# A change to a kernel

A Trainium2 kernel in Tile. Each change is traced through the code before it is run; then its result is given, and at the end why.

## The inputs

From the reference program:

~~~python
D_MODEL = 1024
BATCH = 1
SEQ = 512
DEPTH = 1
CHUNK = 64
N_HEADS = 16
N_KV_HEADS = 4
HEAD_DIM = 64
WINDOW = 128
WINDOW_CHUNKS = WINDOW // CHUNK
N_BUCKETS = 32
MAX_DISTANCE = 128
LRU_WIDTH = D_MODEL
LRU_BLOCKS = 16
LRU_BLOCK = LRU_WIDTH // LRU_BLOCKS
CONV_WIDTH = 4
LRU_C = 8.0
D_FF = 2816
RMS_EPS = 1e-6
Q_W = N_HEADS * HEAD_DIM
KV_W = N_KV_HEADS * HEAD_DIM
IN_W = Q_W + 2 * KV_W + 2 * LRU_WIDTH
N_BRANCHES = 2
NEG_INF = -1e30
kernel_name = "hybrid_rglru_swa_sink_macaron"
_drawn_inputs = setup_inputs
def setup_inputs(seed: int = 0) -> dict:
    key = jax.random.key(seed)
    ks = jax.random.split(key, 32)
    f32 = jnp.float32
    L, D = DEPTH, D_MODEL
    def nrm(k, shape, scale):
        return jax.random.normal(k, shape, f32) * scale
    def gain(k):
        return 1.0 + 0.05 * jax.random.normal(k, (L, D), f32)
    a0 = jax.random.uniform(ks[10], (L, LRU_WIDTH), f32, 0.9, 0.999)
    return {
        "x": jax.random.normal(ks[0], (BATCH, SEQ, D), f32),
        "ffn1_pre_g": gain(ks[1]),
        "ffn1_w1": nrm(ks[2], (L, D, D_FF), D ** -0.5),
        "ffn1_w3": nrm(ks[3], (L, D, D_FF), D ** -0.5),
        "ffn1_w2": nrm(ks[4], (L, D_FF, D), D_FF ** -0.5),
        "ffn1_post_g": gain(ks[5]),
        "mix_pre_g": gain(ks[6]),
        "w_in": nrm(ks[7], (L, D, IN_W), D ** -0.5),
        "conv_w": nrm(ks[8], (L, CONV_WIDTH, LRU_WIDTH), CONV_WIDTH ** -0.5),
        "conv_b": nrm(ks[9], (L, LRU_WIDTH), 0.02),
        "rg_a_w": nrm(ks[11], (L, LRU_BLOCKS, LRU_BLOCK, LRU_BLOCK), LRU_BLOCK ** -0.5),
        "rg_a_b": nrm(ks[12], (L, LRU_WIDTH), 0.1),
        "rg_x_w": nrm(ks[13], (L, LRU_BLOCKS, LRU_BLOCK, LRU_BLOCK), LRU_BLOCK ** -0.5),
        "rg_x_b": nrm(ks[14], (L, LRU_WIDTH), 0.1),
        "lru_lambda": jnp.log(a0) - jnp.log1p(-a0),
        "w_lru_out": nrm(ks[15], (L, LRU_WIDTH, D), LRU_WIDTH ** -0.5),
        "attn_sinks": nrm(ks[16], (L, N_HEADS), 0.5),
        "rel_bias": nrm(ks[17], (N_BUCKETS, N_HEADS), 0.5),
        "w_attn_out": nrm(ks[18], (L, Q_W, D), Q_W ** -0.5),
        "w_gate": nrm(ks[19], (L, D, N_BRANCHES * D), D ** -0.5),
        "b_gate": nrm(ks[20], (L, N_BRANCHES * D), 0.1),
        "w_o": nrm(ks[21], (L, D, D), D ** -0.5),
        "mix_post_g": gain(ks[22]),
        "ffn2_pre_g": gain(ks[23]),
        "ffn2_w1": nrm(ks[24], (L, D, D_FF), D ** -0.5),
        "ffn2_w3": nrm(ks[25], (L, D, D_FF), D ** -0.5),
        "ffn2_w2": nrm(ks[26], (L, D_FF, D), D_FF ** -0.5),
        "ffn2_post_g": gain(ks[27]),
    }
def setup_inputs(seed=0):
    import zlib
    import numpy as np
    out = dict(_drawn_inputs(seed))
    spreads = {}
    factors = {'rg_a_b': 3.773, 'attn_sinks': 8.0, 'ffn2_post_g': 3.935}
    for name, (base, spread) in spreads.items():
        noise = np.random.default_rng([zlib.crc32(name.encode()), seed]).standard_normal(out[name].shape)
        drawn = base * np.exp(spread * noise) if base else spread * noise
        out[name] = __import__('jax').numpy.asarray(drawn.astype(out[name].dtype))
    for name, factor in factors.items():
        out[name] = (out[name] * factor).astype(out[name].dtype)
    return out
~~~

## The kernel

This version passes the check below.

~~~python
from contextlib import ExitStack
import numpy as np
import concourse.bass as bass
import concourse.tile as tile
from concourse import mybir
from concourse._compat import with_exitstack
from concourse.masks import make_identity
F32 = mybir.dt.float32
F32R = mybir.dt.float32r
AF = mybir.ActivationFunctionType
ALU = mybir.AluOpType
P = 128
SEQ = 512
D = 1024
KT = D // P
D_FF = 2816
FT = D_FF // P
NT = SEQ // P
N_HEADS = 16
N_KV = 4
HD = 64
N_BUCKETS = 32
EPS = 1e-6
NEG = -1e30
NREL = 383
V_CW, V_CB, V_BA, V_BX, V_LAM, V_BG, V_G1, V_SINK, V_N = 0, 32, 40, 48, 56, 64, 80, 88, 104
def _onehot():
    oh = np.zeros((N_BUCKETS, NREL + 1), np.float32)
    for c in range(NREL):
        rel = c - 255
        n = abs(rel)
        if n < 8:
            b = n
        else:
            b = 8
            while b < 15 and n * n >= 64 << (b - 7):
                b += 1
        oh[b + (16 if rel > 0 else 0), c] = 1.0
    return oh
@with_exitstack
def hybrid_layer(ctx: ExitStack, tc: tile.TileContext, a: dict, out: bass.AP):
    nc = tc.nc
    act, dve, pool, pe, sp = nc.scalar, nc.vector, nc.gpsimd, nc.tensor, nc.sync
    cp = ctx.enter_context(tc.tile_pool(name="cp", bufs=1))
    sm = ctx.enter_context(tc.tile_pool(name="sm", bufs=4))
    sb = ctx.enter_context(tc.tile_pool(name="sb", bufs=NSLOT))
    pp = ctx.enter_context(tc.tile_pool(name="pp", bufs=8, space=bass.MemoryType.PSUM))
    uid = [0]
    def slot(shape, dt=F32, name="s"):
        uid[0] += 1
        return sb.tile(shape, dt, tag="slot", name=f"{name}_{uid[0]}")
    def bank(name="ps"):
        uid[0] += 1
        return pp.tile([P, 512], F32, tag="ps", name=f"{name}_{uid[0]}")
    def small(w, name="m", bufs=4):
        uid[0] += 1
        return sm.tile([P, w], F32, tag=f"sm{w}", name=f"{name}_{uid[0]}", bufs={1: 11, 4: 12}.get(w, bufs))
    def f32(ap):
        return ap.bitcast(F32)
    ident = cp.tile([P, P], F32, name="ident")
    vec = cp.tile([P, V_N], F32, name="vec")
    chalf = cp.tile([P, KT], F32, name="chalf")
    cneg = cp.tile([P, KT], F32, name="cneg")
    bhalf = cp.tile([P, 4 * KT + 8], F32, name="bhalf")
    bxh = cp.tile([P, 2, KT], F32, name="bxh")
    cp.tile([P, 176], F32, name="gap")
    sm.tile([P, 256], F32, name="gap2", bufs=1)
    uT = cp.tile([P, 2, KT, SEQ], F32R, name="uT")
    h = {}
    h_scr = tc.dram_tile([NT, P, D], F32, name="h_scr")
    def h_load(src):
        for t in range(NT):
            h[t] = slot([P, D], name="h")
            sp.dma_start(out=h[t], in_=src[t])
    order = []
    def want(name, n):
        order.extend((name, i) for i in range(n))
    paired = set()
    def want_ffn(na, nb, n):
        for i in range(n):
            order.extend([(na, i), (nb, i)])
        for i in range(n, FT, 2):
            paired.update(range(len(order), len(order) + 4))
            order.extend([(na, i), (na, i + 1), (nb, i), (nb, i + 1)])
    want_ffn("w1a", "w3a", NC1)
    want("w2a", FT)
    order += [("xr", i) for i in range(8)]
    order += [("wg", i) for i in range(8)]
    order += [("wk", 0), ("wk", 1), ("wv", 0), ("wv", 1)]
    order += [("wq", 0), ("wq", 1)]
    order += [("xg", i) for i in range(8)]
    att_units = [("lru", 0), ("wq", 2), ("wq", 3), ("lru", 1), ("wq", 4), ("wq", 5), ("lru", 2), ("lru", 3)]
    att_units += [("wq", 6), ("lru", 4), ("wq", 7), ("lru", 5), ("lru", 6), ("lru", 7)]
    att_units += [("wg", i) for i in range(8, 16)]
    order += att_units
    order += [("wao", i) for i in range(8)]
    want("wo", 8)
    want_ffn("w1b", "w3b", NC2)
    want("w2b", FT)
    st = {"dma": 0, "split": 0, "get": 0}
    raws, pairs = {}, {}
    loaded = set()
    def dma_one(k):
        if k not in loaded:
            nm, i = order[k]
            raws[k] = slot([P, D], name=f"raw_{nm}{i}")
            sp.dma_start(out=raws[k], in_=a[nm][i * P : (i + 1) * P, :])
            loaded.add(k)
    def dma_to(n):
        while st["dma"] < min(n, len(order)):
            dma_one(st["dma"])
            st["dma"] += 1
    def split_to(n):
        while st["split"] < min(n, len(order)) and st["split"] not in paired:
            k = st["split"]
            dma_to(k + 1)
            r = raws.pop(k)
            hi = slot([P, D], F32R, name="whi")
            lo = slot([P, D], F32R, name="wlo")
            act.activation(hi, r, AF.Copy)
            dve.tensor_tensor(out=lo, in0=r, in1=f32(hi), op=ALU.subtract)
            pairs[k] = (hi, lo)
            st["split"] += 1
    def get(nm, i, ahead=2, rawahead=3):
        k = st["get"]
        assert order[k] == (nm, i), (order[k], nm, i)
        dma_to(k + 1 + ahead)
        split_to(k + 1 + ahead)
        dma_to(st["split"] + rawahead)
        st["get"] += 1
        return pairs.pop(k)
    due = []
    now = [0]
    def later(n, fn, rank=1):
        uid[0] += 1
        due.append((now[0] + n, rank, uid[0], fn))
    def point(flush=False):
        now[0] += 1
        while True:
            first = min((d[0] for d in due), default=None)
            if first is None or (first > now[0] and not flush):
                return
            item = min(d for d in due if d[0] == first) if flush else min((d for d in due if d[0] <= now[0]), key=lambda d: d[1:])
            due.remove(item)
            item[3]()
    def split2(hi, lo, src):
        act.activation(hi, src, AF.Copy)
        dve.tensor_tensor(out=lo, in0=src, in1=f32(hi), op=ALU.subtract)
    def mm_feat(ps, w, c0=0, c1=SEQ, xh=None, xl=None):
        wh, wl = w
        for k in range(KT):
            s = slice(k * P, (k + 1) * P)
            h_ = uT[:, 0, k, c0:c1] if xh is None else xh[k][:, c0:c1]
            l_ = uT[:, 1, k, c0:c1] if xl is None else xl[k][:, c0:c1]
            pe.matmul(ps[:, c0:c1], wh[:, s], h_, start=k == 0, stop=False)
            pe.matmul(ps[:, c0:c1], wl[:, s], h_, start=False, stop=False)
            pe.matmul(ps[:, c0:c1], wh[:, s], l_, start=False, stop=k == KT - 1)
            if c1 - c0 == SEQ and k % 4 == 3:
                point()
    def unit(nm, i, **kw):
        w = get(nm, i)
        ps = bank("f")
        mm_feat(ps, w, **kw)
        return ps
    def mm_tok(acc, x, t, w, first, last, ns=(0, 1)):
        wh, wl = w
        c = slice(t * P, (t + 1) * P)
        for n in ns:
            s = slice(n * 512, (n + 1) * 512)
            pe.matmul(acc[n], x[:, 0, c], wh[:, s], start=first, stop=False)
            pe.matmul(acc[n], x[:, 0, c], wl[:, s], start=False, stop=False)
            pe.matmul(acc[n], x[:, 1, c], wh[:, s], start=False, stop=last)
    def rstd_of(ssq, scale=1.0, during=lambda q: None):
        n = ssq.shape[-1]
        w = 1 if n == 2 else n
        v, q, r, e, r2 = (small(w, x) for x in ("v", "q", "r", "e", "r2"))
        if n == 2:
            dve.tensor_scalar(out=v, in0=ssq[:, 0:1], scalar1=ssq[:, 1:2], scalar2=D * EPS, op0=ALU.add, op1=ALU.add)
        else:
            dve.tensor_scalar(out=v, in0=ssq, scalar1=D * EPS, scalar2=None, op0=ALU.add)
        act.activation(q, v, AF.Sqrt)
        during(q)
        dve.reciprocal(r, q)
        if w == 1:
            dve.scalar_tensor_tensor(out=e, in0=r, scalar=v, in1=r, op0=ALU.mult, op1=ALU.mult)
        else:
            dve.tensor_tensor(out=e, in0=r, in1=r, op=ALU.mult)
            dve.tensor_tensor(out=e, in0=e, in1=v, op=ALU.mult)
        s = scale * D**0.5
        dve.tensor_scalar(out=e, in0=e, scalar1=-0.5 * s, scalar2=1.5 * s, op0=ALU.mult, op1=ALU.add)
        dve.tensor_tensor(out=r2, in0=r, in1=e, op=ALU.mult)
        return r2
    def bcast(name):
        t = slot([P, D], name=f"bc_{name}")
        src = a[name]
        pool.dma_start(out=t, in_=bass.AP(tensor=src.tensor, offset=src.offset, ap=[[0, P], [1, D]]))
        return t
    def post_norm(acc, t, gpost, scale, dst, after=None):
        ss = small(2, "ss")
        fg = slot([P, D], name="fg")
        junk = slot([P, D], name="junk")
        cs = [slice(n * 512, (n + 1) * 512) for n in range(2)]
        for n, c in enumerate(cs):
            act.activation(junk[:, c], acc[n], AF.Square, accum_out=ss[:, n : n + 1])
        dve.tensor_tensor(out=fg[:, cs[0]], in0=acc[0], in1=gpost[:, cs[0]], op=ALU.mult)
        r = rstd_of(ss, scale, lambda q: dve.tensor_tensor(out=fg[:, cs[1]], in0=acc[1], in1=gpost[:, cs[1]], op=ALU.mult))
        for n in range(2):
            c = slice(n * 512, (n + 1) * 512)
            dve.scalar_tensor_tensor(out=dst[:, c], in0=fg[:, c], scalar=r, in1=h[t][:, c], op0=ALU.mult, op1=ALU.add)
            if after:
                after(n, c)
    def norms(acc, t, gpost, scale, gpre, spill):
        hg = slot([P, D], name="hg")
        junk = slot([P, D], name="junk")
        ss = small(2, "ss")
        def half(n, c):
            act.activation(junk[:, c], h[t][:, c], AF.Square, accum_out=ss[:, n : n + 1])
            dve.tensor_tensor(out=hg[:, c], in0=h[t][:, c], in1=gpre[:, c], op=ALU.mult)
        post_norm(acc, t, gpost, scale, h[t], half)
        if spill:
            sp.dma_start(out=h_scr[t], in_=h.pop(t))
        r = rstd_of(ss)
        dve.tensor_scalar(out=hg[:, :512], in0=hg[:, :512], scalar1=r, scalar2=None, op0=ALU.mult)
        act.activation(hg[:, 512:], hg[:, 512:], AF.Copy, scale=r)
        return hg
    def transpose_mm(hg):
        banks = []
        for half in range(2):
            ps = bank("tr")
            for k in range(4):
                kk = half * 4 + k
                pe.transpose(ps[:, k * P : (k + 1) * P], hg[:, kk * P : (kk + 1) * P], ident)
            banks.append(ps)
        return banks
    def transpose_out(banks, t, xf=None):
        c = slice(t * P, (t + 1) * P)
        for half, ps in enumerate(banks):
            ks = slice(half * 4, half * 4 + 4)
            v = ps.rearrange("p (k c) -> p k c", k=4)
            act.activation(uT[:, 0, ks, c], v, AF.Copy)
            dve.tensor_tensor(out=uT[:, 1, ks, c], in0=v, in1=f32(uT[:, 0, ks, c]), op=ALU.subtract)
        if xf:
            transpose_xf(banks, t, xf)
    def transpose_xf(banks, t, xf):
        for half, ps in enumerate(banks):
            v = ps.rearrange("p (k c) -> p k c", k=4)
            act.activation(xf[half, t // 2][:, :, (t % 2) * P : (t % 2 + 1) * P], v, AF.Copy)
    def tok_gemm(nm, xs, n, R, gpost_name, scale, gpre_name, first, x_to=None, xf=None, spill=False):
        F = n - R
        acc = {}
        w = {}
        def accs(t):
            if t not in acc:
                acc[t] = [bank("acc"), bank("acc")]
            return acc[t]
        pre = min(2, F)
        x_to = x_to or (lambda k: None)
        for k in range(pre):
            x_to(k + 1)
            w[k] = get(nm, k, ahead=pre - k + 1)
        if pre:
            for tt in ((0, 1), (2, 3)):
                for k in range(pre):
                    for t in tt:
                        mm_tok(accs(t), xs[k], t, w[k], k == 0, False)
                        if t % 2:
                            point()
        for k in range(pre, F):
            x_to(k + 2)
            w[k] = get(nm, k, ahead=2 + (R - 2) * (k + 1) // F)
            for t in range(NT):
                mm_tok(accs(t), xs[k], t, w[k], k == 0, False)
                if t % 2:
                    point()
        point(True)
        for k in range(F, n):
            x_to(k + 1)
            w[k] = get(nm, k, ahead=max(0, n - 1 - k), rawahead=2)
        gpost = bcast(gpost_name)
        gpre = bcast(gpre_name) if gpre_name else None
        us, trs = {}, {}
        split_to(st["get"] + len(first))
        dma_to(st["split"] + 2)
        for t in range(NT):
            for ns in ((0,), (1,)):
                for k in range(F, n):
                    mm_tok(accs(t), xs[k], t, w[k], k == 0, k == n - 1, ns)
            if not gpre_name:
                o = slot([P, D], name="o")
                def store(nn, c, t=t, o=o):
                    sp.dma_start(out=out[t * P : (t + 1) * P, c], in_=o[:, c])
                post_norm(acc[t], t, gpost, scale, o, store)
                continue
            if t == NT - 1:
                break
            if t >= 1:
                trs[t - 1] = transpose_mm(us[t - 1])
            if t == NT - 2:
                transpose_out(trs[t - 1], t - 1)
            us[t] = norms(acc[t], t, gpost, scale, gpre, spill)
            if t == NT - 2 and xf:
                transpose_xf(trs[t - 1], t - 1, xf)
            elif t == 1:
                transpose_out(trs[t - 1], t - 1, xf)
        if not gpre_name:
            return
        t = NT - 1
        ws, bs = [], []
        for i, key in enumerate(first):
            ws.append(get(*key, ahead=len(first) - 1 - i, rawahead=2))
            bs.append(bank("f"))
            if i == len(first) - 1:
                trs[t] = transpose_mm(us[t])
                transpose_out(trs[t], t)
                if xf:
                    transpose_xf(trs[t - 1], t - 1, xf)
                    transpose_xf(trs[t], t, xf)
            mm_feat(bs[i], ws[i], 0, 256)
            if i == 0:
                trs[t - 1] = transpose_mm(us[t - 1])
                us[t] = norms(acc[t], t, gpost, scale, gpre, spill)
                transpose_out(trs[t - 1], t - 1)
        get_ahead()
        for w_, b in zip(ws, bs):
            mm_feat(b, w_, 256, 512)
        return bs
    def get_ahead():
        split_to(st["get"] + 2)
        dma_to(st["split"] + 3)
    def silu_mul(ps1, ps3, R=None):
        t = slot([P, 2, SEQ], name="sw")
        if R is None:
            act.activation(t[:, 0, :], ps1, AF.Silu)
            dve.tensor_tensor(out=t[:, 1, :], in0=ps3, in1=t[:, 0, :], op=ALU.mult)
        else:
            dve.tensor_tensor(out=t[:, 0, :], in0=ps1, in1=R, op=ALU.mult)
            dve.tensor_tensor(out=t[:, 1, :], in0=ps3, in1=R, op=ALU.mult)
            act.activation(t[:, 0, :], t[:, 0, :], AF.Silu)
            dve.tensor_tensor(out=t[:, 1, :], in0=t[:, 1, :], in1=t[:, 0, :], op=ALU.mult)
        return t[:, 1, :]
    class Hidden:
        def __init__(self):
            self.f, self.t, self.done = [], {}, 0
        def to(self, n):
            while self.done < min(n, len(self.f)):
                hT = slot([P, 2, SEQ], F32R, name="hT")
                split2(hT[:, 0, :], hT[:, 1, :], self.f[self.done])
                self.f[self.done] = None
                self.t[self.done] = hT
                self.done += 1
        def __getitem__(self, k):
            return self.t[k]
    QH = 4 * P
    def mm_s(wa, x, ps, more=False):
        wh, wl = wa
        for k in range(4):
            s = slice(k * P, (k + 1) * P)
            xh, xl = x(0, k), x(1, k)
            first = k == 0 and not more
            pe.matmul(ps, wh[:, s], xh, start=first, stop=False, skip_group_check=True)
            pe.matmul(ps, wl[:, s], xh, start=False, stop=False, skip_group_check=True)
            pe.matmul(ps, wh[:, s], xl, start=False, stop=k == 3, skip_group_check=True)
        point()
    class Pairs:
        def __init__(self, na, nb, f0, X, hid):
            self.jobs = [(nm, f) for f in range(f0, FT, 2) for nm in (na, nb)]
            self.na, self.X, self.hid = na, X, hid
            self.k0 = order.index((na, f0))
            self.w, self.c1, self.ready = {}, {}, set()
        def raws(self, m):
            k = self.k0 + 2 * len(self.jobs)
            dma_to(min(self.k0 + 2 * m + 2, k) + max(0, m + 1 - len(self.jobs)))
        def prep(self, m, i, eng=None):
            if m >= len(self.jobs) or (m, i) in self.ready:
                return
            self.ready.add((m, i))
            k = self.k0 + 2 * m
            if i == 0:
                if k not in loaded or k + 1 not in loaded:
                    self.raws(m)
                s12, s34 = slot([P, 2 * QH], name="S12"), slot([P, 2 * QH], name="S34")
                self.w[m] = {"r": (raws.pop(k), raws.pop(k + 1)), "s": (s12, s34)}
            W = self.w[m]
            (ra, rb), (s12, s34) = W["r"], W["s"]
            a11, a12, a21, a22 = ra[:, :QH], ra[:, QH:], rb[:, :QH], rb[:, QH:]
            def both(src, w=2 * QH):
                hi = slot([P, w], F32R, name="whi")
                lo = slot([P, w], F32R, name="wlo")
                split2(hi, lo, src)
                return hi, lo
            def halves(p, a, b):
                W[a] = p[0][:, :QH], p[1][:, :QH]
                W[b] = p[0][:, QH:], p[1][:, QH:]
            if i == 0:
                e = eng or pool
                e.tensor_tensor(out=s12[:, :QH], in0=a21, in1=a22, op=ALU.add)
                e.tensor_tensor(out=s12[:, QH:], in0=s12[:, :QH], in1=a11, op=ALU.subtract)
                e.tensor_tensor(out=s34[:, QH:], in0=a12, in1=s12[:, QH:], op=ALU.subtract)
                e.tensor_tensor(out=s34[:, :QH], in0=a11, in1=a21, op=ALU.subtract)
            elif i == 1:
                halves(both(ra), "a11", "a12")
            elif i == 2:
                halves(both(s12), "s1", "s2")
            elif i == 3:
                halves(both(s34), "s3", "s4")
            elif i == 4:
                t = slot([P, 2, QH], F32R, name="w22")
                split2(t[:, 0, :], t[:, 1, :], a22)
                W["a22"] = t[:, 0, :], t[:, 1, :]
                del W["r"], W["s"]
        def run(self, tail, hooks={}):
            X = self.X
            assert st["get"] == st["split"] == self.k0, (st, self.k0)
            st["get"] = st["split"] = self.k0 + 2 * len(self.jobs)
            last = lambda: None
            for n, (nm, f) in enumerate(self.jobs):
                W = self.w.pop(n)
                first = nm == self.na
                tmp = slot([P, 4, 256], name="ct")
                q1, q5, u, v = (tmp[:, i, :] for i in range(4))
                c = slot([P, 2, SEQ], name="cc")
                if first:
                    self.c1[f] = c
                bu, bx, bc = (bank("c")[:, :256] for _ in range(3))
                at = lambda i: [f() for f in hooks.get((n, i), ())]
                mm_s(W["a11"], X["b11"], bu)
                act.activation(q1, bu, AF.Copy)
                at(1)
                mm_s(W["s1"], X["t1"], bx)
                act.activation(q5, bx, AF.Copy)
                at(2)
                last()
                self.prep(n + 1, 1)
                mm_s(W["s2"], X["t2"], bu, True)
                del W["s1"], W["s2"]
                act.activation(u, bu, AF.Copy)
                at(3)
                if n == len(self.jobs) - 1:
                    tail()
                self.prep(n + 1, 2)
                def c11():
                    mm_s(W["a12"], X["b21"], bc)
                    del W["a11"], W["a12"]
                    dve.tensor_tensor(out=c[:, 0, :256], in0=bc, in1=q1, op=ALU.add)
                if n < len(self.jobs) - 1:
                    c11()
                mm_s(W["s4"], X["b22"], bx, True)
                dve.tensor_tensor(out=c[:, 0, 256:], in0=bx, in1=u, op=ALU.add)
                self.prep(n + 1, 3)
                mm_s(W["s3"], X["t3"], bu, True)
                del W["s3"], W["s4"]
                act.activation(v, bu, AF.Copy)
                dve.tensor_tensor(out=c[:, 1, 256:], in0=v, in1=q5, op=ALU.add)
                if n == len(self.jobs) - 1:
                    c11()
                if not first:
                    c1 = self.c1[f]
                    dve.tensor_tensor(out=c1[:, 0, :], in0=c1[:, 0, :], in1=c[:, 0, :], op=ALU.mult)
                    dve.tensor_tensor(out=c1[:, 1, 256:], in0=c1[:, 1, 256:], in1=c[:, 1, 256:], op=ALU.mult)
                self.prep(n + 1, 4)
                self.prep(n + 2, 0)
                self.raws(n + 3)
                def last(W=W, bu=bu, c=c, f=f, first=first):
                    mm_s(W.pop("a22"), X["t4"], bu, True)
                    if first:
                        act.activation(c[:, 1, :256], bu, AF.Silu)
                        act.activation(c[:, 0, :], c[:, 0, :], AF.Silu)
                        act.activation(c[:, 1, 256:], c[:, 1, 256:], AF.Silu)
                    else:
                        c1 = self.c1.pop(f)
                        dve.tensor_tensor(out=c1[:, 1, :256], in0=bu, in1=c1[:, 1, :256], op=ALU.mult)
                        self.hid.f += [c1[:, 0, :], c1[:, 1, :]]
            last()
    NS = 3
    raw3 = [slot([P, D], name="raw_first") for _ in range(NS)]
    pair3 = [(slot([P, D], F32R, name="whi"), slot([P, D], F32R, name="wlo")) for _ in range(NS)]
    st["dma"] = st["split"] = st["get"] = NS
    xts = [slot([P, 2, SEQ], name="xt") for _ in range(KT // 2)]
    def load_x(k, q=sp):
        q.dma_start(out=xts[k // 2][:, k % 2, :], in_=a["xT"][k * P : (k + 1) * P, :])
    def load_w(u, kp):
        nm, i = order[u]
        c = slice(kp * 2 * P, (kp + 1) * 2 * P)
        sp.dma_start(out=raw3[u][:, c], in_=a[nm][i * P : (i + 1) * P, c])
    warm = slot([P, 512], F32R, name="warm")
    dve.memset(f32(warm), 0.0)
    psw = bank("w")
    for _ in range(WARM):
        pe.matmul(psw, warm[:, :P], warm, start=True, stop=True)
    load_x(0, act)
    tiny = small(4, "tiny")
    dve.memset(tiny, 1.0)
    act.activation(tiny, tiny, AF.Sqrt)
    sp.dma_start(out=vec, in_=a["vec"])
    for kp in range(KT // 2):
        load_w(0, kp)
        if kp:
            load_x(2 * kp)
        load_w(1, kp)
        load_w(2, kp)
        load_x(2 * kp + 1)
    dma_to(NS + 2)
    h_load([a["x"][t * P : (t + 1) * P, :] for t in range(NT)])
    hid, X1 = Hidden(), {}
    pairs_a = Pairs("w1a", "w3a", NC1, X1, hid)
    dma_one(pairs_a.k0)
    dma_one(pairs_a.k0 + 1)
    make_identity(nc, ident)
    ones = slot([P, P], name="ones")
    pool.memset(ones, 1.0)
    oh = slot([N_BUCKETS, NREL + 1 + N_HEADS], name="oh")
    pool.dma_start(out=oh[:, : NREL + 1], in_=a["onehot"])
    pool.dma_start(out=oh[:, NREL + 1 :], in_=a["rel_bias"])
    ps = [bank("f") for _ in range(NS)]
    def split_first(u, kp):
        c = slice(kp * 2 * P, (kp + 1) * 2 * P)
        hi, lo = pair3[u]
        split2(hi[:, c], lo[:, c], raw3[u][:, c])
    for k in range(KT):
        if k % 2 == 0:
            split_first(0, k // 2)
        g = vec[:, V_G1 + k : V_G1 + k + 1]
        xk = xts[k // 2][:, k % 2, :]
        act.activation(uT[:, 0, k, :], xk, AF.Copy, scale=g)
        dve.scalar_tensor_tensor(out=uT[:, 1, k, :], in0=xk, scalar=g, in1=f32(uT[:, 0, k, :]), op0=ALU.mult, op1=ALU.subtract)
        if k % 2 == 0:
            split_first(1, k // 2)
            split_first(2, k // 2)
        s_ = slice(k * P, (k + 1) * P)
        for (hi, lo), p_ in zip(pair3, ps):
            pe.matmul(p_, hi[:, s_], uT[:, 0, k, :], start=k == 0, stop=False)
            pe.matmul(p_, lo[:, s_], uT[:, 0, k, :], start=False, stop=False)
            pe.matmul(p_, hi[:, s_], uT[:, 1, k, :], start=False, stop=k == KT - 1)
    del raw3, pair3, hi, lo
    split_to(NS + 2)
    s4 = small(NT, "s4")
    for t in range(NT):
        junk = slot([P, D], name="junk")
        act.activation(junk, h[t], AF.Square, accum_out=s4[:, t : t + 1])
    r = rstd_of(s4, during=lambda q: act.activation(tiny, q, AF.Silu))
    dgs = slot([P, NT, P], name="dgs")
    for t in range(NT):
        dve.tensor_scalar(out=dgs[:, t, :], in0=ident, scalar1=r[:, t : t + 1], scalar2=None, op0=ALU.mult)
    pairs_a.prep(0, 0, dve)
    ps.append(unit("w3a", 1))
    pse = bank("e")
    pe.matmul(pse[:N_HEADS, : NREL + 1], oh[:, NREL + 1 :], oh[:, : NREL + 1], start=True, stop=True)
    erow = slot([N_HEADS, NREL + 1], name="erow")
    act.activation(erow, pse[:N_HEADS, : NREL + 1], AF.Copy)
    scr = tc.dram_tile([N_HEADS, P, NREL], F32, name="bias_scr")
    ev = erow[:, :NREL]
    pool.dma_start(out=scr, in_=bass.AP(tensor=ev.tensor, offset=ev.offset, ap=[ev.ap[0], [0, P], ev.ap[1]]))
    Rb = slot([P, SEQ], name="Rb")
    psr = bank("r")
    for t in range(NT):
        pe.matmul(psr[:, t * P : (t + 1) * P], ones, dgs[:, t, :], start=True, stop=True)
    act.activation(Rb, psr, AF.Copy)
    pairs_a.prep(0, 1)
    hid.f += [silu_mul(ps[0], ps[1], Rb), silu_mul(ps[2], ps[3], Rb)]
    pairs_a.prep(0, 2)
    later(1, lambda: pairs_a.prep(0, 3))
    later(2, lambda: pairs_a.prep(0, 4))
    def softplus():
        lam = vec[:, V_LAM : V_LAM + KT]
        z = [small(KT, "z", 5) for _ in range(5)]
        act.activation(z[0], lam, AF.Abs)
        act.activation(z[1], z[0], AF.Exp, scale=-1.0)
        dve.tensor_scalar(out=z[2], in0=z[1], scalar1=2.0, scalar2=None, op0=ALU.add)
        dve.reciprocal(z[2], z[2])
        dve.tensor_tensor(out=z[1], in0=z[1], in1=z[2], op=ALU.mult)
        dve.tensor_tensor(out=z[2], in0=z[1], in1=z[1], op=ALU.mult)
        dve.tensor_scalar(out=z[3], in0=z[2], scalar1=1.0 / 17, scalar2=1.0 / 15, op0=ALU.mult, op1=ALU.add)
        for c in (13, 11, 9, 7, 5, 3, 1):
            dve.tensor_tensor(out=z[3], in0=z[3], in1=z[2], op=ALU.mult)
            dve.tensor_scalar(out=z[3], in0=z[3], scalar1=1.0 / c, scalar2=None, op0=ALU.add)
        dve.tensor_tensor(out=z[3], in0=z[3], in1=z[1], op=ALU.mult)
        dve.tensor_scalar(out=z[4], in0=lam, scalar1=-1.0, scalar2=0.0, op0=ALU.mult, op1=ALU.max)
        dve.scalar_tensor_tensor(out=z[3], in0=z[3], scalar=2.0, in1=z[4], op0=ALU.mult, op1=ALU.add)
        dve.tensor_scalar(out=chalf, in0=z[3], scalar1=2.0, scalar2=None, op0=ALU.mult)
        dve.tensor_scalar(out=cneg, in0=z[3], scalar1=-4.0, scalar2=None, op0=ALU.mult)
        dve.tensor_scalar(out=bhalf, in0=vec[:, V_BA : V_BG + 16], scalar1=0.5, scalar2=None, op0=ALU.mult)
        for par in range(2):
            for r0 in (0, 64):
                dve.tensor_scalar(
                    out=bxh[r0 : r0 + 64, par, :], in0=vec[64 * par : 64 * par + 64, V_BX : V_BX + KT],
                    scalar1=0.5, scalar2=None, op0=ALU.mult)
    def swiglu_units(na, nb, f0, f1, hid, R=None):
        for f in range(f0, f1):
            p1, p3 = unit(na, f), unit(nb, f)
            later(1, lambda p1=p1, p3=p3: hid.f.append(silu_mul(p1, p3, R)))
    def uview(hh, th):
        return lambda e, k: uT[:, e, 4 * hh + k, th * 256 : th * 256 + 256]
    def pair_view(p):
        return lambda e, k: p[e][:, k, :]
    def sums(xf):
        t = [slot([P, 4, 256], name="T") for _ in range(4)]
        pool.tensor_tensor(out=t[2], in0=xf[1, 1], in1=xf[0, 1], op=ALU.subtract)
        dve.tensor_tensor(out=t[0], in0=xf[0, 1], in1=xf[0, 0], op=ALU.subtract)
        dve.tensor_tensor(out=t[1], in0=xf[1, 1], in1=t[0], op=ALU.subtract)
        dve.tensor_tensor(out=t[3], in0=xf[1, 0], in1=t[1], op=ALU.subtract)
        return t
    def to_slots(src):
        p = slot([P, 4, 256], F32R, name="Xh"), slot([P, 4, 256], F32R, name="Xl")
        split2(p[0], p[1], src)
        return pair_view(p)
    def to_uT(src, hh, th):
        v = [uT[:, e, 4 * hh : 4 * hh + 4, th * 256 : th * 256 + 256] for e in range(2)]
        split2(v[0], v[1], src)
        return uview(hh, th)
    xn, tn = {(hh, th): slot([P, 4, 256], name="xn") for hh in range(2) for th in range(2)}, []
    def norm_x(k):
        for th in range(2):
            c = slice(th * 256, th * 256 + 256)
            dve.scalar_tensor_tensor(
                out=xn[k // 4, th][:, k % 4, :], in0=xts[k // 2][:, k % 2, c],
                scalar=vec[:, V_G1 + k : V_G1 + k + 1], in1=Rb[:, c], op0=ALU.mult, op1=ALU.mult)
    for k in range(KT):
        later(2 + k // 2, lambda k=k: norm_x(k))
    later(6, lambda: xts.clear())
    later(6, lambda: tn.extend(sums(xn)))
    later(7, lambda: X1.update(b11=to_slots(xn[0, 0])))
    later(9, lambda: X1.update(t1=to_slots(tn[0])))
    later(11, lambda: X1.update(t2=to_slots(tn[1])))
    end = 2 * 2 * (NC1 - 2)
    for i, at_ in enumerate((end - 5, end - 2, end - 1)):
        later(at_, lambda i=i: pairs_a.prep(1, i))
    swiglu_units("w1a", "w3a", 2, NC1, hid, Rb)
    point(True)
    X1["b21"] = to_uT(xn[1, 0], 1, 0)
    late = {
        (0, 1): [lambda: X1.update(b22=to_uT(xn[1, 1], 1, 1))],
        (0, 2): [lambda: X1.update(t3=to_uT(tn[2], 0, 1))],
        (0, 3): [lambda: X1.update(t4=to_uT(tn[3], 0, 0)), tn.clear, xn.clear],
    }
    def w2_ahead():
        hid.to(1)
        split_to(st["split"] + 1)
        hid.to(2)
        split_to(st["split"] + 1)
    pairs_a.run(w2_ahead, late)
    X1 = pairs_a = late = None
    later(10, softplus)
    bs = tok_gemm("w2a", hid, FT, RF, "ffn1_post_g", 0.5, "mix_pre_g", [("xr", i) for i in range(4)], hid.to, spill=True)
    hid = None
    def rg_load():
        r = slot([P, KT, P], name="rgraw")
        for nm, cs in (("rg_a_w", (0, 64)), ("rg_x_w", (64, 0))):
            v = a[nm].rearrange("(i two) p q -> two p i q", two=2)
            for par, c in enumerate(cs):
                pool.dma_start(out=r[64 * par : 64 * par + 64, :, c : c + 64], in_=v[par])
        hi = slot([P, KT, P], F32R, name="rghi")
        lo = slot([P, KT, P], F32R, name="rglo")
        act.activation(hi, r, AF.Copy)
        dve.tensor_tensor(out=lo, in0=r, in1=f32(hi), op=ALU.subtract)
        return hi, lo
    rgw = rg_load()
    def vcol(base, i):
        return vec[:, base + i : base + i + 1]
    def hcol(base, i):
        return bhalf[:, base - V_BA + i : base - V_BA + i + 1]
    def conv(ps, i):
        s0 = slot([P, 2, SEQ], name="xc_t")
        lru[i] = s0
        xc = s0[:, 0, :]
        act.activation(xc, ps, AF.Identity, scale=vcol(V_CW, 24 + i), bias=vcol(V_CB, i))
        for sh in (1, 2, 3):
            dve.scalar_tensor_tensor(
                out=xc[:, sh:], in0=ps[:, : SEQ - sh], scalar=vcol(V_CW, 8 * (3 - sh) + i),
                in1=xc[:, sh:], op0=ALU.mult, op1=ALU.add)
    def rg_gates(i):
        s0 = lru[i]
        s1 = slot([P, 2, SEQ], name="ig_e")
        lru[i] = (s0, s1)
        xs = slot([P, 2, SEQ], F32R, name="xcs")
        xc, t, ig = s0[:, 0, :], s0[:, 1, :], s1[:, 0, :]
        split2(xs[:, 0, :], xs[:, 1, :], xc)
        def products():
            ps = bank("r"), bank("i")
            for n, (w, x) in enumerate(((0, 0), (1, 0), (0, 1))):
                for p_, r_ in zip(ps, (slice(0, 64), slice(64, P))):
                    pe.matmul(p_, rgw[w][r_, i, :], xs[r_, x, :], start=n == 0, stop=n == 2)
            def gates():
                lo_, up = slice(0, 64), slice(64, P)
                for p_, r_ in zip(ps, (lo_, up)):
                    act.activation(t[r_], p_[r_], AF.Tanh, scale=0.5, bias=hcol(V_BA, i)[r_])
                for par, (p_, r_, o_) in enumerate(((ps[0], up, lo_), (ps[1], lo_, up))):
                    act.activation(ig[o_], p_[r_], AF.Tanh, scale=0.5, bias=bxh[r_, par, i : i + 1])
                dve.scalar_tensor_tensor(out=ig, in0=ig, scalar=1.0, in1=xc, op0=ALU.add, op1=ALU.mult)
            later(1, gates, 2)
        later(RG_LAG, products)
    def rg_decay(i):
        s0, s1 = lru[i]
        t, ig, e = s0[:, 1, :], s1[:, 0, :], s1[:, 1, :]
        act.activation(e, t, AF.Exp, scale=cneg[:, i : i + 1], bias=cneg[:, i : i + 1])
        act.activation(t, t, AF.Tanh, scale=chalf[:, i : i + 1], bias=chalf[:, i : i + 1])
        def factors():
            dve.scalar_tensor_tensor(out=ig, in0=e, scalar=1.0, in1=ig, op0=ALU.add, op1=ALU.mult)
            dve.scalar_tensor_tensor(out=e, in0=e, scalar=1.0, in1=t, op0=ALU.add, op1=ALU.mult)
            dve.tensor_scalar(out=e, in0=e, scalar1=-1.0, scalar2=1.0, op0=ALU.mult, op1=ALU.add)
        later(1, factors, 3)
    def rg_scan(i):
        s0, s1 = lru[i]
        t, ig, a_ = s0[:, 1, :], s1[:, 0, :], s1[:, 1, :]
        act.activation(t, t, AF.Sqrt, scale=0.25)
        def scan():
            dve.tensor_tensor(out=ig, in0=t, in1=ig, op=ALU.mult)
            dve.tensor_tensor_scan(t, a_, ig, 0.0, op0=ALU.mult, op1=ALU.add)
            lru[i] = s0
        later(SCAN_LAG[i], scan, 3)
    lru = {}
    for i, p in enumerate(CONV_AT):
        later(p, lambda i=i: conv(xr_ps[i], i))
    for i, p in enumerate(RG_AT):
        later(p, lambda i=i: rg_gates(i))
    for i in range(8):
        later(DECAY_AT[i], lambda i=i: rg_decay(i), 3)
        later(SCAN_AT[i], lambda i=i: rg_scan(i), 3)
    xr_ps = dict(enumerate(bs))
    for i in range(4, 8):
        xr_ps[i] = unit("xr", i)
    gz = {}
    def gate_out(i, ps):
        if i % 2 == 0:
            gz[i // 2] = slot([P, 2, SEQ], name="g")
        act.activation(gz[i // 2][:, i % 2, :], ps, AF.Tanh, scale=0.5, bias=hcol(V_BG, i))
    for i in range(8):
        ps = unit("wg", i)
        later(1, lambda i=i, ps=ps: gate_out(i, ps))
    KS = {}
    def k_out(i, ps):
        ks = {r0: slot([P, 2, SEQ], F32R, name="KS") for r0 in (0, 64)}
        for r0, k_ in ks.items():
            act.activation(k_[0:64, 0, :], ps[r0 : r0 + 64, :], AF.Copy)
            act.activation(k_[64:128, 0, :], ps[r0 : r0 + 64, :], AF.Copy)
        for r0, k_ in ks.items():
            dve.tensor_tensor(out=k_[r0 : r0 + 64, 1, :], in0=ps[r0 : r0 + 64, :], in1=f32(k_[r0 : r0 + 64, 0, :]), op=ALU.subtract)
        for r0, k_ in ks.items():
            o0 = 64 - r0
            act.activation(k_[o0 : o0 + 64, 1, :], f32(k_[r0 : r0 + 64, 1, :]), AF.Copy)
            KS[2 * i + r0 // 64] = k_
    for i in range(2):
        ps = unit("wk", i)
        later(1, lambda i=i, ps=ps: k_out(i, ps))
    wv = [get("wv", i) for i in range(2)]
    V2 = [slot([P, 2, N_KV, 2, HD], F32R, name="V") for _ in range(2)]
    def v_out(t, o):
        v = o.rearrange("p (g d) -> p g d", g=N_KV)
        split2(V2[t // 2][:, t % 2, :, 0, :], V2[t // 2][:, t % 2, :, 1, :], v)
    for t in range(NT):
        ps = bank("v")
        c = slice(t * P, (t + 1) * P)
        o = ps[:, :256]
        for k in range(KT):
            wh, wl = wv[k // 4]
            s = slice((k % 4) * 256, (k % 4 + 1) * 256)
            pe.matmul(o, uT[:, 0, k, c], wh[:, s], start=k == 0, stop=False)
            pe.matmul(o, uT[:, 0, k, c], wl[:, s], start=False, stop=False)
            pe.matmul(o, uT[:, 1, k, c], wh[:, s], start=False, stop=k == KT - 1)
        later(1, lambda t=t, o=o: v_out(t, o))
        point()
    QS = {}
    def q_out(i, ps):
        q_ = slot([P, 2, SEQ], F32R, name="QS")
        sc = HD ** -0.5
        for j, r0 in ((0, 0), (1, 64)):
            act.activation(q_[0:64, j, :], ps[r0 : r0 + 64, :], AF.Copy, scale=sc)
        for j, r0 in ((0, 0), (1, 64)):
            dve.scalar_tensor_tensor(out=q_[64:128, j, :], in0=ps[r0 : r0 + 64, :], scalar=sc, in1=f32(q_[0:64, j, :]), op0=ALU.mult, op1=ALU.subtract)
        QS[i] = q_
    for i in range(2):
        ps = unit("wq", i)
        later(1, lambda i=i, ps=ps: q_out(i, ps))
    ys = []
    def y_out(i, ps):
        t = slot([P, 2, SEQ], name="ge")
        act.activation(t[:, 0, :], ps, AF.Gelu_apprx_tanh)
        dve.tensor_tensor(out=t[:, 1, :], in0=t[:, 0, :], in1=lru.pop(i)[:, 1, :], op=ALU.mult)
        y = slot([P, 2, SEQ], F32R, name="y")
        split2(y[:, 0, :], y[:, 1, :], t[:, 1, :])
        ys.append(y)
    for i in range(8):
        ps = unit("xg", i)
        later(1, lambda i=i, ps=ps: y_out(i, ps))
    def ya_out(i, ps):
        m = gz[i // 2][:, i % 2, :]
        dve.scalar_tensor_tensor(out=m, in0=m, scalar=1.0, in1=ps, op0=ALU.add, op1=ALU.mult)
    BT, OH, OL, at = {}, {}, {}, {}
    def bias_load(g):
        BT[g] = slot([P, 4, 256], name="BT")
        for hh in range(4):
            s = scr[4 * g + hh]
            pool.dma_start(out=BT[g][:, hh, :], in_=bass.AP(tensor=s.tensor, offset=s.offset + 127, ap=[[NREL - 1, P], [1, 256]]))
        pool.memset(BT[g][0:64, :, 192:256], NEG)
        pool.memset(BT[g][64:128, :, 0:64], NEG)
    def att_s(g, j):
        n = 256 if j else 128
        k0 = (j - 1) * P if j else 0
        b0 = 256 - n
        pt = slot([P, 4, 256], name="P")
        m, ng, d, es = (small(4, x) for x in ("m", "ng", "d", "es"))
        sk = vec[:, V_SINK + 4 * g : V_SINK + 4 * g + 4]
        pss = []
        for hp in range(2):
            ps = bank("s")
            for hh in range(2):
                x = 2 * hp + hh
                o = ps[:, hh * 256 : hh * 256 + n]
                lq = QS[2 * g + x // 2][:, x % 2, j * P : (j + 1) * P]
                pe.matmul(o, lq, KS[g][:, 0, k0 : k0 + n], start=True, stop=False)
                pe.matmul(o, lq, KS[g][:, 1, k0 : k0 + n], start=False, stop=True)
            pss.append(ps)
        def scores():
            for x in range(4):
                dve.tensor_tensor_reduce(
                    out=pt[:, x, b0:256], in0=pss[x // 2][:, (x % 2) * 256 : (x % 2) * 256 + n], in1=BT[g][:, x, b0:256],
                    scale=1.0, scalar=sk[:, x : x + 1], op0=ALU.add, op1=ALU.max, accum_out=m[:, x : x + 1])
            dve.tensor_scalar(out=ng, in0=m, scalar1=-1.0, scalar2=None, op0=ALU.mult)
            dve.tensor_tensor(out=es, in0=sk, in1=m, op=ALU.subtract)
        def exps():
            for x in range(4):
                act.activation(pt[:, x, b0:256], pt[:, x, b0:256], AF.Exp, bias=ng[:, x : x + 1], accum_out=d[:, x : x + 1])
            act.activation(es, es, AF.Exp)
        def factors():
            dve.tensor_tensor(out=d, in0=d, in1=es, op=ALU.add)
            dve.reciprocal(d, d)
            for x in range(4):
                pool.tensor_scalar(out=pt[:, x, b0:256], in0=pt[:, x, b0:256], scalar1=d[:, x : x + 1], scalar2=None, op0=ALU.mult)
            at[(g, j)] = pt
        later(ATT_LAG[0], scores, 0)
        later(ATT_LAG[0], exps, 2)
        later(ATT_LAG[1], factors, 3)
        later(ATT_LAG[2], lambda: att_t(g, j))
    def att_t(g, j):
        pt = at.pop((g, j))
        kts = (0, 1) if j else (1,)
        PH = slot([P, 2, 512], F32R, name="PH")
        PL = slot([P, 2, 512], F32R, name="PL")
        pss = [bank("pt") for _ in kts]
        for ps, kt in zip(pss, kts):
            for x in range(4):
                pe.transpose(ps[:, x * P : (x + 1) * P], pt[:, x, kt * P : (kt + 1) * P], ident)
        def out():
            for ps, kt in zip(pss, kts):
                split2(PH[:, kt, :], PL[:, kt, :], ps)
        later(ATT_LAG[3], out)
        later(ATT_LAG[4], lambda: att_o(g, j, PH, PL, kts))
    def att_o(g, j, PH, PL, kts):
        if j == 0:
            OH[g] = slot([P, 2, SEQ], F32R, name="OH")
            OL[g] = slot([P, 2, SEQ], F32R, name="OL")
        ps = bank("o")
        for kt in kts:
            tk = j - 1 + kt
            v = V2[tk // 2][:, tk % 2, g, :, :]
            pe.matmul(ps, v, PH[:, kt, :], start=kt == kts[0], stop=False)
            pe.matmul(ps, v, PL[:, kt, :], start=False, stop=kt == 1)
        cq = slice(j * P, (j + 1) * P)
        def out():
            both = slot([P, 768], name="o")
            lo = both[0:64, :512]
            if j % 2:
                dve.tensor_copy(lo, ps[64:128, :])
            else:
                act.activation(lo, ps[64:128, :], AF.Copy)
            o = both[:, 512:].rearrange("p (a q) -> p a q", a=2)
            hi_, lo_ = (x.rearrange("p (pr par q) -> p pr par q", pr=2, par=2) for x in (ps[0:64, :], lo))
            for par, r0 in ((0, 0), (1, 64)):
                dve.tensor_tensor(out=o[r0 : r0 + 64, :, :], in0=hi_[:, :, par, :], in1=lo_[:, :, par, :], op=ALU.add)
            later(1, lambda: split(o))
        def split(o):
            act.activation(OH[g][:, :, cq], o, AF.Copy)
            pool.tensor_tensor(out=OL[g][:, :, cq], in0=o, in1=f32(OH[g][:, :, cq]), op=ALU.subtract)
        later(ATT_LAG[5], out)
    steps = [(g, j) for g in range(N_KV) for j in range(4)]
    def emit_step(n):
        g, j = steps[n]
        if j == 0 and g + 1 < N_KV:
            bias_load(g + 1)
        att_s(g, j)
    w_lru = get("lru", 0)
    point(True)
    bias_load(0)
    for n in range(len(steps)):
        later(1 + int(n * ATT_STEP) + (n >= 4), lambda n=n: emit_step(n))
    for nm, i in att_units:
        if nm == "lru":
            w = get(nm, i) if i else w_lru
            ps = bank("f")
            mm_feat(ps, w, xh=[y[:, 0, :] for y in ys], xl=[y[:, 1, :] for y in ys])
            later(1, lambda i=i, ps=ps: ya_out(i, ps))
            if i == 7:
                ys.clear()
            continue
        ps = unit(nm, i)
        if nm == "wq":
            later(1, lambda i=i, ps=ps: q_out(i, ps))
        else:
            later(1, lambda i=i, ps=ps: gate_out(i, ps))
    w = get("wao", 0)
    point(True)
    xh = [OH[k // 2][:, k % 2, :] for k in range(KT)]
    xl = [OL[k // 2][:, k % 2, :] for k in range(KT)]
    mg = []
    def mg_out(i, ps):
        t = gz[4 + i // 2][:, i % 2, :]
        dve.scalar_tensor_tensor(out=t, in0=t, scalar=1.0, in1=ps, op0=ALU.add, op1=ALU.mult)
        dve.tensor_tensor(out=t, in0=t, in1=gz[i // 2][:, i % 2, :], op=ALU.add)
        m = slot([P, 2, SEQ], F32R, name="mg")
        act.activation(m[:, 0, :], t, AF.Copy, scale=0.5)
        dve.scalar_tensor_tensor(out=m[:, 1, :], in0=t, scalar=0.5, in1=f32(m[:, 0, :]), op0=ALU.mult, op1=ALU.subtract)
        mg.append(m)
    for i in range(8):
        if i:
            w = get("wao", i)
        ps = bank("f")
        mm_feat(ps, w, xh=xh, xl=xl)
        later(1, lambda i=i, ps=ps: mg_out(i, ps))
    del xh, xl, OH, OL, KS, QS, BT
    h_load([h_scr[t] for t in range(NT)])
    xf = {(hh, th): slot([P, 4, 256], name="xf") for hh in range(2) for th in range(2)}
    bs = tok_gemm("wo", mg, KT, RO, "mix_post_g", 1.0, "ffn2_pre_g", [("w1b", 0), ("w3b", 0), ("w1b", 1), ("w3b", 1)], xf=xf)
    hid = Hidden()
    X2, tn = {"b11": uview(0, 0), "b21": uview(1, 0), "b22": uview(1, 1)}, []
    later(1, lambda: hid.f.append(silu_mul(bs[0], bs[1])))
    later(2, lambda: hid.f.append(silu_mul(bs[2], bs[3])))
    later(1, lambda: tn.extend(sums(xf)))
    later(2, lambda: xf.clear())
    for i in range(3):
        later(2 + i, lambda i=i: X2.update({f"t{i + 1}": to_slots(tn[i])}))
    pairs_b = Pairs("w1b", "w3b", NC2, X2, hid)
    end = 2 * 2 * (NC2 - 2)
    for i, at_ in enumerate((end - 7, end - 4, end - 3, end - 2, end - 1)):
        later(at_, lambda i=i: pairs_b.prep(0, i))
    later(end, lambda: pairs_b.prep(1, 0))
    swiglu_units("w1b", "w3b", 2, NC2, hid)
    point(True)
    X2["t4"] = to_uT(tn[3], 0, 1)
    tn.clear()
    pairs_b.run(w2_ahead)
    X2 = pairs_b = None
    tok_gemm("w2b", hid, FT, RF, "ffn2_post_g", 0.5, None, [], hid.to)
CONV_AT = (0, 1, 2, 4, 5, 6, 8, 10)
RG_AT = (7, 11, 13, 15, 17, 19, 21, 23)
WARM = 9
ATT_STEP = 2.2
ATT_LAG = (1, 1, 4, 1, 3, 1)
RG_LAG = 2
DECAY_AT = (11, 15, 17, 19, 21, 23, 25, 27)
SCAN_AT = (29, 29, 30, 30, 31, 31, 32, 32)
SCAN_LAG = (1, 2, 2, 3, 3, 4, 4, 5)
NSLOT = 42
RF = 7
RO = 6
NC1 = 6
NC2 = 4
def _cols(w):
    k, f = w.shape
    return np.ascontiguousarray(w.reshape(k // P, P, f // P, P).transpose(2, 1, 0, 3)).reshape(-1, k)
def _chan(v):
    return v.reshape(-1, P).T
def kernel(**inputs):
    import concourse.bacc as _bacc
    from concourse.bass_utils import run_bass_kernel_spmd as _run
    i = {k: np.asarray(v) for k, v in inputs.items()}
    x = i["x"].reshape(SEQ, D)
    w_in = i["w_in"][0]
    wv = w_in[:, 1280:1536].reshape(2, 4, P, 256).transpose(0, 2, 1, 3).reshape(2 * P, D)
    vec = np.concatenate(
        [
            _chan(i["conv_w"][0]), _chan(i["conv_b"][0]), _chan(i["rg_a_b"][0]), _chan(i["rg_x_b"][0]),
            _chan(i["lru_lambda"][0]), _chan(i["b_gate"][0]), _chan(i["ffn1_pre_g"][0]),
            np.broadcast_to(i["attn_sinks"][0], (P, N_HEADS)),
        ],
        axis=1,
    )
    host = {
        "x": x, "xT": x.T, "vec": vec, "onehot": _onehot(), "rel_bias": i["rel_bias"],
        "w1a": _cols(i["ffn1_w1"][0]), "w3a": _cols(i["ffn1_w3"][0]), "w2a": i["ffn1_w2"][0],
        "wq": _cols(w_in[:, :1024]), "wk": _cols(w_in[:, 1024:1280]), "wv": wv,
        "xr": _cols(w_in[:, 1536:2560]), "xg": _cols(w_in[:, 2560:]),
        "rg_a_w": i["rg_a_w"][0], "rg_x_w": i["rg_x_w"][0],
        "lru": _cols(i["w_lru_out"][0]), "wao": _cols(i["w_attn_out"][0]), "wg": _cols(i["w_gate"][0]),
        "wo": i["w_o"][0],
        "w1b": _cols(i["ffn2_w1"][0]), "w3b": _cols(i["ffn2_w3"][0]), "w2b": i["ffn2_w2"][0],
        "ffn1_post_g": i["ffn1_post_g"][0], "mix_pre_g": i["mix_pre_g"][0], "mix_post_g": i["mix_post_g"][0],
        "ffn2_pre_g": i["ffn2_pre_g"][0], "ffn2_post_g": i["ffn2_post_g"][0],
    }
    nc = _bacc.Bacc("TRN2", target_bir_lowering=False, num_devices=1)
    arrays, aps = {}, {}
    for name, v in host.items():
        v = np.ascontiguousarray(v)
        arrays[f"in_{name}_dram"] = v
        aps[name] = nc.dram_tensor(f"in_{name}_dram", v.shape, mybir.dt.from_np(v.dtype), kind="ExternalInput").ap()
    out = nc.dram_tensor("out_0_dram", (SEQ, D), F32, kind="ExternalOutput").ap()
    with tile.TileContext(nc) as tc:
        with tc.manual_schedule():
            hybrid_layer(tc, aps, out)
    r = _run(nc, [arrays], core_ids=[0])
    return r.results[0]["out_0_dram"].reshape(1, SEQ, D)
~~~

## The check

Each version is built for the chip and then run in the instruction-level simulator with its race detector on. The run must end, and the outputs must be finite and agree with the reference within bounds. A version can fail by a data race, a semaphore race, a deadlock, NaN or inf, wrong values, a read of memory that it has not written, or a refusal by the build. The simulator fills memory that was never written with NaN and refuses most reads of bytes that still belong to an earlier tile. Tile gives a tile its slot at its first write; tiles of one tag take their slots in the order in which the code first writes them, while other ready work may be reordered; a deadlock over slots is found when the kernel is built. The race detector takes semaphore waits and drains, with what follows from them, as order. Queue order serves between TensorE's matmuls and transposes, except in the row-tile case below; on another engine it does not order a compute instruction's write after an earlier compute instruction's read, whatever the distance. It also counts as data races, when nothing orders them, two engines on one PSUM bank and 32-partition quadrant, reads included; two matmuls from different row tiles of one tiling mode into one bank and quadrant; and two Pool instructions in which different Q7 cores both read or both write the same 16 partitions, the cores being counted from each operand's start partition. A wait on an engine's compute instruction covers its earlier compute instructions. Most reads of SBUF or PSUM bytes last written under another tensor's name are refused, padding included.

## Change 1, to the kernel above

~~~diff
--- before.py
+++ after.py
@@ -487,10 +487,10 @@
     psw = bank("w")
     for _ in range(WARM):
         pe.matmul(psw, warm[:, :P], warm, start=True, stop=True)
-    load_x(0, act)
     tiny = small(4, "tiny")
     dve.memset(tiny, 1.0)
     act.activation(tiny, tiny, AF.Sqrt)
+    load_x(0, act)
     sp.dma_start(out=vec, in_=a["vec"])
     for kp in range(KT // 2):
         load_w(0, kp)
@@ -675,19 +675,27 @@
         xc, t, ig = s0[:, 0, :], s0[:, 1, :], s1[:, 0, :]
         split2(xs[:, 0, :], xs[:, 1, :], xc)
         def products():
-            ps = bank("r"), bank("i")
-            for n, (w, x) in enumerate(((0, 0), (1, 0), (0, 1))):
-                for p_, r_ in zip(ps, (slice(0, 64), slice(64, P))):
-                    pe.matmul(p_, rgw[w][r_, i, :], xs[r_, x, :], start=n == 0, stop=n == 2)
-            def gates():
-                lo_, up = slice(0, 64), slice(64, P)
-                for p_, r_ in zip(ps, (lo_, up)):
-                    act.activation(t[r_], p_[r_], AF.Tanh, scale=0.5, bias=hcol(V_BA, i)[r_])
-                for par, (p_, r_, o_) in enumerate(((ps[0], up, lo_), (ps[1], lo_, up))):
-                    act.activation(ig[o_], p_[r_], AF.Tanh, scale=0.5, bias=bxh[r_, par, i : i + 1])
-                dve.scalar_tensor_tensor(out=ig, in0=ig, scalar=1.0, in1=xc, op0=ALU.add, op1=ALU.mult)
-            later(1, gates, 2)
-        later(RG_LAG, products)
+            for p in rg_wait:
+                p["ps"] = bank("r"), bank("i")
+            for p in rg_wait:
+                for n, (w, x) in enumerate(((0, 0), (1, 0), (0, 1))):
+                    for p_, r_ in zip(p["ps"], (slice(0, 64), slice(64, P))):
+                        pe.matmul(p_, rgw[w][r_, p["i"], :], p["xs"][r_, x, :], start=n == 0, stop=n == 2)
+                later(1, p["gates"], 2)
+            rg_wait.clear()
+        def gates():
+            lo_, up = slice(0, 64), slice(64, P)
+            ps = me["ps"]
+            for p_, r_ in zip(ps, (lo_, up)):
+                act.activation(t[r_], p_[r_], AF.Tanh, scale=0.5, bias=hcol(V_BA, i)[r_])
+            for par, (p_, r_, o_) in enumerate(((ps[0], up, lo_), (ps[1], lo_, up))):
+                act.activation(ig[o_], p_[r_], AF.Tanh, scale=0.5, bias=bxh[r_, par, i : i + 1])
+            dve.scalar_tensor_tensor(out=ig, in0=ig, scalar=1.0, in1=xc, op0=ALU.add, op1=ALU.mult)
+        me = {"i": i, "xs": xs, "gates": gates}
+        rg_wait.append(me)
+        if i % 2:
+            later(RG_LAG, products)
+    rg_wait = []
     def rg_decay(i):
         s0, s1 = lru[i]
         t, ig, e = s0[:, 1, :], s1[:, 0, :], s1[:, 1, :]
~~~

### Trace

1. The diff, hunk by hunk.
 - Hunk 1 moves `load_x(0, act)`, a DMA into `xts[0][:, 0, :]` issued from the ScalarE queue, below the `tiny` memset and the Sqrt table warm-up.
 - Hunk 2a replaces the per-block `products` by one that loops over a list `rg_wait`. It takes two PSUM banks per entry (tag `ps`, 8 buffers) and then issues six matmuls per entry.
 - Hunk 2b lifts `gates` out of `products`. It reads its banks from `me["ps"]` and writes `t = s0[:, 1, :]` and `ig = s1[:, 0, :]`.
 - Hunk 2c appends `me` to the list and schedules `products` only when `i % 2`.
 - Hunk 2d creates `rg_wait = []` after the function.
 - `CONV_AT`, `RG_AT`, `RG_LAG`, `DECAY_AT` and `SCAN_AT` are untouched.

2. Hunk 1: could the move change slot order or leave a read early? `tiny` comes from tag `sm4`, not `slot`. In tag `slot` the first writes here remain `warm`, then `xts[0]`, then `raw3`. The load merely issues after one small activation. Only timing moves.

3. Hunk 2d and the closures: is each name bound when it is used? `rg_gates` runs only from `point()`, and the first such call follows `rg_wait = []`. `me` is assigned before `gates` can run, and `me["ps"]` is set in `products` before `later(1, p["gates"], 2)`. `p["i"]` and `p["xs"]` carry the right block, and `t`, `ig`, `xc` and `i` belong to each call's own closure. `rg_wait.clear()` follows both loops. Eight blocks make four complete pairs, so no entry is left over.

4. Hunk 2a, banks and row tiles. For one entry, `zip(p["ps"], (slice(0, 64), slice(64, P)))` sends row tile 0 to the first bank and row tile 64 to the second. Two entries use four distinct banks, so no bank receives both row tiles within a group. Each bank's group keeps `start=n == 0`, `stop=n == 2`. Accumulation is sound.

5. PSUM count at the busiest place. The pair takes four banks together where two were taken before. The convs of blocks 0 to 7 fall at points 0, 1, 2, 4, 5, 6, 8 and 10, so the `xr` banks have been read by then. At point 13 one `wg` bank is filling and at most one more awaits `gate_out`. That is about six of eight, and every reader is already emitted or comes at a later point without needing a further bank first. No cycle shows.

6. Slots: `xs` of an even block now lives until the odd block's products, four points longer for block 0 and two for the others. That is one extra slot at a time out of 42. The printed lines show no wait that closes into a cycle.

7. The schedule: does `gates(i)` still precede `rg_decay(i)`? Let B be `now[0]` when the loops over `CONV_AT`, `RG_AT`, `DECAY_AT` and `SCAN_AT` run. Before the change, block 0 had `rg_gates` at B+7, `products` at B+9, `gates` at B+10 and `rg_decay` at B+11.
 After it, `rg_gates(0)` at B+7 only appends. `rg_gates(1)` runs at B+11 and calls `later(RG_LAG, products)`, giving B+13. That calls `later(1, p["gates"], 2)`, giving B+14 for both blocks.
 `DECAY_AT[0]` is 11, so `rg_decay(0)` runs at B+11, three points before `gates(0)`.

8. The other blocks, by the same sum (`RG_AT[odd]` + 3 against `DECAY_AT`):
 - Block 1: gates 14, decay 15, in order.
 - Block 2: gates 15+3 = 18, decay 17, reversed.
 - Block 3: 18 against 19, in order.
 - Block 4: 22 against 21, reversed.
 - Block 5: 22 against 23, in order.
 - Block 6: 26 against 25, reversed.
 - Block 7: 26 against 27, in order.
 All four even blocks are reversed.

9. Could a flush or a rank restore the order? `point()` without flush takes only entries with `d[0] <= now[0]`, so B+14 entries cannot run at B+11. Each full-width `mm_feat` makes two points: `xr` 4 to 7 cover B+1 to B+8, `wg` 0 covers B+9 and B+10, and `wg` 1 covers B+11 and B+12. The next `point(True)` stands after the `xg` units, and even a flush goes by due time first. Rank breaks ties only: at B+11 `rg_gates(1)` (rank 1) precedes `rg_decay(0)` (rank 3), which does not help block 0.

10. What does `rg_decay(0)` read at B+11? `lru[0]` is already `(s0, s1)`, set at B+7, so Python does not stop. Its first line is `act.activation(e, t, AF.Exp, scale=cneg..., bias=cneg...)` with `t = s0[:, 1, :]`.
 Who has written those bytes under the name of `s0`? `conv` does `s0 = slot([P, 2, SEQ], name="xc_t")` and writes only `xc = s0[:, 0, :]`: the Identity activation fills it and three DVE ops update it. `rg_gates(0)` reads `xc` into `xs`. The Tanh in `gates(0)`, meant to be the first writer of `s0[:, 1, :]`, is emitted later.
 Tile derives dependencies from the accesses as they are traced, so this read gets no wait on a later write. The gates' write becomes a write-after-read instead.

11. What lies there: `s0` sits in a slot of tag `slot`, which earlier tiles have used through the first feed-forward block. The upper 2 KiB per partition holds an earlier tile's data, or the NaN fill if no tile reached it. Either way it is read before being written under `s0`, and the simulator refuses it.

12. Were the refusal absent, `factors(0)` at B+12 would also read `ig` before `gates(0)` writes it, and `gates(0)` would later overwrite `t` with the raw Tanh. Those are consequences of the same reversal.

13. Weighing. The DMA move, closures, banks and row tiles hold. The pairing delays the even blocks' gates past an unchanged `DECAY_AT`, on every schedule, since both the decay and the late gates follow program order. The first fault to be met is expected to be the Exp of `rg_decay(0)` reading `s0[:, 1, :]` before any write. A build deadlock would come earlier, but nothing traced forms a cycle. Non-finite or wrong values would come only after that read.

Verdict before the run: it reads memory that it has not written, or goes out of bounds (chance of passing: 3 in 100).

### Result

The version read memory that it had not written, or went out of bounds.

~~~text
RuntimeError: Attempt to read data for sbuf tensor xc_t_615_3903 (id: 488) accessed memory that's potentially conflicting with
  - hT_476_3239 (line 51, id: 394)
~~~

## Trying a fix

Step 10 found it: `xc_t_615_3903` (id 488), likely block 0's `s0`, is read above `xc` while those bytes still belong to `hT_476_3239` (line 51, id 394), the older tile step 11 foresaw. Every even block's decay must follow its paired gates, due at 14, 18, 22, 26.

~~~diff
--- before.py
+++ after.py
@@ -954,5 +954,5 @@
 ATT_LAG = (1, 1, 4, 1, 3, 1)
 RG_LAG = 2
-DECAY_AT = (11, 15, 17, 19, 21, 23, 25, 27)
+DECAY_AT = (15, 15, 19, 19, 23, 23, 27, 27)
 SCAN_AT = (29, 29, 30, 30, 31, 31, 32, 32)
 SCAN_LAG = (1, 2, 2, 3, 3, 4, 4, 5)
~~~

Each decay now falls one point after its pair's gates, so `t` and `ig` are written before use. The last `factors` fall at 28, before the first scan at 29. No tile's first write or last use moves, and the failing version already built, so slots and PSUM banks should hold: the pair needs about six of eight banks. What remains is a fault that the refused read hid in the paired matmuls. Chance of passing: 92 in 100.

The patched version passed the check.

The pass bears the cause out for block 0, whose decay now falls at 15, after its gates at 14; the patched version was not run on a chip. The patch cures the fault and keeps the grouped matmuls, but it moves more than the fault needed. The blocks are not grouped in pairs: at point 13 `rg_gates(2)` and `products` have the same due time and rank, and `rg_gates(2)` has the smaller `uid`, so it appends its entry first. The groups are blocks 0 to 2, then 3 and 4, then 5 and 6, then 7, with their gates at 14, 18, 22 and 26. So the decays of blocks 2, 4 and 6 already followed their gates, and in the patched version they fall five points after them, not one. By this sum `DECAY_AT[0]` was the only entry that had to move; that version was not run. "The pair needs about six of eight banks" is false too: at point 13 the three entries take six banks while `wg` 1 and `wg` 2 hold two more, which makes eight of eight. Moving `RG_AT`'s odd-block entries earlier was another place. "No tile's first write or last use moves" is false: block 0's `s1` was first written by Exp, now by its gates' Tanh. The moved `load_x` was not tested alone.

## Why change 1 failed

The rule comes from the check: most reads of bytes last written under another tensor's name are refused, and this Exp's was. Tile gives a read no wait on a write that the code emits later. Before the change block 0's gates fell at 10, one point ahead of its decay. A chip would be harmed too (not run): the decay would use stale data, and the later gates would overwrite `t`.

The trace in hindsight. Steps 7 and 10 decided it and hold: the gates of block 0 at B+14 against `rg_decay(0)` at B+11, and `conv` writing only `s0[:, 0, :]`. Step 8 is false for blocks 2, 4 and 6: their gates fall at 14, 18 and 22, ahead of their decays at 17, 21 and 25, so only block 0 is reversed. Step 13 repeats the error for the even blocks, and the four complete pairs of step 3 are groups of three, two, two and one, though no entry is left over. Step 5's count of six banks is eight. Step 6 is wrong on the `xs` of blocks 2, 4 and 6, whose products come two points earlier than before the change, not later. The result settles step 11's alternative: the bytes held an earlier tile's data rather than the NaN fill. It also shows that the build got through, as steps 5 and 6 expected in spite of their counts. Step 12's second reading, `factors(0)` using `ig` before `gates(0)`, is cured by the same repair: in the patched version `factors(0)` falls at 16, after 14. The number in the message's tile name was not derived, but block 0 is the only block whose decay comes before its gates, so the tile is its `s0`.

To carry over. When a change delays a producer that is scheduled by hand-set points, recompute its new point for each index, settling equal points by the scheduler's own tie rule, and compare it with the untouched table that schedules its reader, checking which half of the tile anyone has written by then.
